# Transformer block: adaptive norms, sparse attention, matrix-memory branch, merge, feed-forward

A Trainium2 kernel in Tile, and a series of changes to it. Each change is traced through the code, then its result is given.

The kernel runs one block over 256 rows of width 2048. A projection's fp32 weight tile is usually loaded into tag `w`, rounded to a high part on ScalarE and reduced to a low remainder on VectorE, and TensorE adds three products of the high and low parts in PSUM. The input projections work through K in `GROUPS` of 3, 6 and 7 blocks, while a `Ticker` interleaves the modulation products over `w_ada`, whose chunks arrive by DMA in the tiles of `ring` or of tag `w` and are summed into `modc`. Data waits follow from the accesses to each tile; `behind` adds only NoSync ordering edges that bind the scheduler. Slots are limited to 7 for `w`, 4 each for `wh` and `wl`, 8 for `t2` and 4 banks in each PSUM pool.

## The inputs

The reference program's inputs, by name, type and shape:

~~~text
x: float32 [1, 256, 2048]
c: float32 [1, 2048]
w_ada: float32 [1, 2048, 12288]
b_ada: float32 [1, 12288]
w_in: float32 [1, 2048, 9760]
cmp_pe: float32 [1, 2, 32, 128]
cmp_w1: float32 [1, 2, 4096, 256]
cmp_w2: float32 [1, 2, 256, 128]
ml_conv_w: float32 [1, 4, 1024]
ml_conv_b: float32 [1, 1024]
ml_gate_b: float32 [1, 8]
ml_norm_g: float32 [1, 1024]
w_br_nsa: float32 [1, 1024, 2048]
w_br_ml: float32 [1, 1024, 2048]
w_o: float32 [1, 2048, 2048]
w_up: float32 [1, 2048, 11264]
ffn_conv_w: float32 [1, 3, 5632]
ffn_conv_b: float32 [1, 5632]
w_down: float32 [1, 5632, 2048]
ln_g: float32 [1, 2, 2048]
ln_b: float32 [1, 2, 2048]
~~~

## The kernel

This version passes the check below. Parts that the changes do not touch are left out, as marked.

~~~python
from contextlib import ExitStack
import concourse.bass as bass
import concourse.tile as tile
from concourse import mybir
from concourse._compat import with_exitstack
F32 = mybir.dt.float32
F32R = mybir.dt.float32r
AF = mybir.ActivationFunctionType
ALU = mybir.AluOpType
AX = mybir.AxisListType
PSUM = bass.MemoryType.PSUM
P = 128
S = 256
D = 2048
KD = D // P
H, G, HPG, HD = 8, 2, 4, 128
NCMP = 15
CMP_LEN, CMP_STRIDE = 32, 16
MH, MDV = 4, 256
DFF = 5632
KF = DFF // P
ALPHA = 2 ** 0.25
EPS = 1e-5
NEG = -1e30
SCALE = HD ** -0.5
NBLK = 24
NDOWN = 4 * 11
NEV = 100
GROUPS = (3, 6, 7)
STEPS = (((0, 1), (2, 3), (4,), (5,)), ((0, 1), (2, 3), (4, 5), (6,)))
PACE = ((28, 0.51), (54, 0.3), (96, 0.55))
FIRST = 2
HELD = 4
GR1, GR2 = 1.0, 0.5
UR = 0.5
NT2 = 8
RATES = (1.0, 0.75, 0.55)
WB = (7, 4, 4)
NU0, NU1 = 4, 1
NREST = 46
NIDLE = 12, 6
OFFB, OFFA, OFFN = (16, 48), 48, 64
MORD = (0, 2, 1, 3)
PTV = 2
YA = 2
AHEAD, AHEADMOD, FIRST2 = {6: (11, 12), 7: (13,), 8: (15,)}, 15, 3
ACOLS = 2596
AW = 392
A_MO, A_G, A_IF, A_V, A_MV = 0, 1024, 1048, 1056, 1568
(R_CW, R_CB, R_PE, R_NG, C_U, C_CADD, C_C01, C_SEL, C_ONE, R_N) = (
    0, 32, 40, 104, 112, 240, 272, 304, 336, 344)
R_ID, R_C, R_BADA, R_HEAD = 0, 128, 144, 240
R_FB, R_FN = 3 * KF, 4 * KF
class Chunks(list):
    def __getitem__(self, i):
        return list.__getitem__(self, i[1])
def order_b(gi):
    kn = GROUPS[gi]
    held, free = range(2 * HELD), range(2 * HELD, 2 * HELD + 8)
    if gi:
        parts = [(ks, g) for ks in STEPS[gi - 1] for g in ((free, held) if ks[-1] == kn - 1 and gi == 1 else (held, free))]
    else:
        parts = [([k], g) for ks in ((0, 1), (2,)) for g in (free, held) for k in ks]
    return [(b, ks) for ks, g in parts for b in g] + [(b, range(kn)) for b in range(16, NBLK)]
@with_exitstack
def build(ctx: ExitStack, tc: tile.TileContext, d, out, dbg=None):
    nc = tc.nc
    dbg = dbg or {}
    def dump(name, ap):
        if name in dbg:
            nc.sync.dma_start(dbg[name], ap)
    p0 = ctx.enter_context(tc.tile_pool(name="p0", bufs=1))
    wp = ctx.enter_context(tc.tile_pool(name="wp", bufs=1))
    psm = ctx.enter_context(tc.tile_pool(name="psm", bufs=4, space=PSUM))
    psa = ctx.enter_context(tc.tile_pool(name="psa", bufs=4, space=PSUM))
    head = p0.tile([P, R_HEAD], F32, name="head")
    prm = cst = p0.tile([P, R_N], F32, name="prm")
    nc.sync.dma_start(head, d["head"])
    epsc = p0.tile([P, 1], F32, name="epsc")
    nc.vector.memset(epsc, EPS)
    modc = p0.tile([P, 6, KD], F32, name="modc")
    parts = p0.tile([P, 2, KD, 2], F32, name="parts")
    st0 = p0.tile([P, 4, 6], F32, name="st_0", tag="st", bufs=2)
    xt = p0.tile([P, 2, D], F32, name="xt", tag="t16")
# ... lines 85 to 88 left out
    def mm(o, lhsT, rhs, start, stop):
        nc.tensor.matmul(o, lhsT, rhs, start=start, stop=stop)
    def t2(shape, name, dt=F32):
        return p0.tile(shape, dt, name=name, tag="t2", bufs=NT2)
    def bank(pool, name, dt=F32):
        return pool.tile([P, 512], dt, name=name, tag="b")
    def load(src, after=None):
        n = src.shape[-1]
        t = wp.tile([P, 1024], F32, name="w", tag="w", bufs=WB[0])
        ins = nc.sync.dma_start(t[:, :n], src)
        if after:
            behind(ins, after)
        return t
    lows, xlows, fresh, moved = [], [], [], []
    pairs, wides, blocks, added = {}, {}, [], []
    def behind(ins, other):
        tc.add_manual_dep(ins.ins, other.ins.name, mybir.DependencyInfo(
            mybir.DependencyClass.NoSync, mybir.DependencyReason.DATA), reason="order")
    def halves(off):
        return [wp.tile([P, 1024 + OFFN], F32R, name=nm, tag=nm, bufs=b)[:, off:off + 1024]
                for nm, b in (("wh", WB[1]), ("wl", WB[2]))]
    def load_split(src, off=0, t=None, after=None, n0=None):
        n = src.shape[-1]
        if t is None:
            t = load(src)
        wh, wl = halves(off)
        hi = nc.scalar.copy(wh[:, :n], t[:, :n])
        while moved:
            behind(moved.pop(0)(), hi)
        lows.append(nc.vector.tensor_sub(wl[:, :n], t[:, :n], wh[:, :n]))
        if after:
            behind(lows[-1], after)
        while added and n0 not in AHEAD[7]:
            behind(lows[-1], added.pop())
        pairs[n0] = hi, lows[-1]
        for nth, ns in AHEAD.items():
            if n0 in ns and nth in wides:
                behind(wides[nth], lows[-1])
        if n0 == AHEADMOD and blocks:
            behind(blocks[0], hi)
        if fresh:
            fresh[1] -= 1
            if fresh[1] < 0:
                behind(hi, fresh[0])
                fresh.clear()
        return wh, wl
    def split_into(t, hi, lo):
        nc.scalar.copy(hi, t)
        nc.vector.tensor_sub(lo, t, hi)
    def mm_b(ps, wh, wl, i, xt, k, start, stop):
        a, b = wh[:, i * P:(i + 1) * P], wl[:, i * P:(i + 1) * P]
        mm(ps, a, xt[:, k, 0, :], start, False)
        mm(ps, a, xt[:, k, 1, :], False, False)
        mm(ps, b, xt[:, k, 0, :], False, stop)
    def mm_a(ps, xt, k, t, wh, wl, start, stop):
        xh, xl = xt[:, k, 0, t * P:(t + 1) * P], xt[:, k, 1, t * P:(t + 1) * P]
        mm(ps, xh, wh, start, False)
        mm(ps, xh, wl, False, False)
        mm(ps, xl, wh, False, stop)
    def rstd_steps(var, out_ap, n, nm, after=None):
        t = p0.tile([P, 3, 8], F32, name="rs_" + nm, tag="rs", bufs=4)
        v, s, q = t[:, 0, :n], t[:, 1, :n], t[:, 2, :n]
        root = nc.scalar.activation(s, var, AF.Sqrt, bias=epsc)
        if after:
            behind(root, after)
        nc.vector.tensor_scalar(v, var, EPS, -0.5, op0=ALU.add, op1=ALU.mult)
        yield
# ... lines 156 to 164 left out
        yield
    def rstd(var, out_ap, n, nm, after=None):
        for _ in rstd_steps(var, out_ap, n, nm, after):
            pass
# ... lines 169 to 174 left out
    crow = p0.tile([P, D], F32, name="crow")
    for i in range(4):
        ps = bank(psm, "ps_c")
        for j in range(4):
            nc.tensor.transpose(ps[:, j * P:(j + 1) * P], cs[:, 4 * i + j:4 * i + j + 1].to_broadcast([P, P]),
                                ident)
        nc.scalar.copy(crow[:, i * 512:(i + 1) * 512], ps)
    ring, cyclic, wide, summed = [], [], [], []
    nc.vector.memset(parts, 0.0)
    def ada_chunk(m, k):
        if ring and ring[0] is None:
            ring.pop(0)
        elif ring:
            t = ring.pop(0)
            if cyclic:
                ring.append(t)
            r = (m * KD + k) * 2
            nth = len(wide)
            wide.append(nc.sync.dma_start(t.rearrange("p (i n) -> p i n", i=2),
                                          d["w_ada"][r:r + 2].rearrange("i p n -> p i n")))
            def products():
                ins = nc.vector.scalar_tensor_tensor(t, t, 1.0, crow, op0=ALU.mult, op1=ALU.mult,
                                                     accum_out=parts[:, row(m), k, 0:1])
                for order in (lows, summed):
                    if order:
                        behind(ins, order[-1])
                if nth in AHEAD:
                    wides[nth] = ins
                    for n in AHEAD[nth]:
                        if n in pairs:
                            behind(ins, pairs[n][1])
                while xlows:
                    behind(xlows.pop(0)(), ins)
            yield products, True
            return
        for i in range(2):
            t = load(d["w_ada"][(m * KD + k) * 2 + i])
            def products(t=t, i=i):
                ins = nc.vector.scalar_tensor_tensor(
                    t, t, 1.0, crow[:, i * 1024:(i + 1) * 1024], op0=ALU.mult, op1=ALU.mult,
                    accum_out=parts[:, row(m), k, i:i + 1])
                if lows:
                    behind(ins, lows[-1])
            yield products, i == 1
    def ada_cols(m, n, k0, k1, then=None):
        one = ring and ring[0] is not None
        for k in range(k0, k1):
            for i in range(n):
                for products, whole in ada_chunk(m + i, k):
                    if (k, i, whole) != (k1 - 1, n - 1, True):
                        yield products
        def last():
            products()
            o, v = modc[:, m:m + n, k0:k1], parts[:, row(m):row(m) + n, k0:k1, :]
            if not one:
                nc.vector.tensor_add(o, v[:, :, :, 0], v[:, :, :, 1])
            summed.append(nc.vector.tensor_add(o, v[:, :, :, 0] if one else o, bada[:, m:m + n, k0:k1]))
            added[:] = [summed[-1]] if ring and len(wide) > 4 else []
            if then:
                then()
        yield last
    def ada_rows(m, dst, c):
        yield from ada_cols(m, 1, 8 * c, 8 * c + 8)
        for _ in range(YA):
            yield
        for i in range(2):
            k = 8 * c + 4 * i
            ps = bank(psa, "ps_adar")
            for j in range(4):
                nc.tensor.transpose(ps[:, j * P:(j + 1) * P],
                                    modc[:, m, k + j:k + j + 1].to_broadcast([P, P]), ident)
            nc.scalar.copy(dst[:, k * P:(k + 4) * P], ps)
        yield
    def run_all(g):
        for f in g:
            if f:
                f()
    class Ticker:
        def __init__(self):
            self.q, self.credit, self.late = [], 0.0, []
        def add(self, g, front=False):
            self.q.insert(min(1, len(self.q)) if front else len(self.q), g)
        def flush(self):
            late, self.late = self.late, []
            for f in late:
                f()
# ... lines 261 to 272 left out
        def force(self):
            self.flush()
            f = next(self.q[0], 1)
            if f == 1:
                self.q.pop(0)
            elif f:
                f()
        def drain(self):
            self.flush()
            while self.q:
                run_all(self.q.pop(0))
            self.credit = 0.0
    tk = Ticker()
    gst = ExitStack()
    pg = gst.enter_context(tc.tile_pool(name="pg", bufs=1))
    def big(name, offset=0):
        t = p0.tile([P, 2 * KD * S + OFFN], F32R, name=name, tag="hT")[:, offset:offset + 2 * KD * S]
        return t.rearrange("p (k a b) -> p k a b", k=KD, a=2)
    hT = big("hT")
    nT = pg.tile([P, KD, S], F32, name="nT", tag="u16")
    def ln_stats(src, nm):
        st = p0.tile([P, 4, 6], F32, name="st_" + nm, tag="st", bufs=2)
        for c in range(4):
            nc.vector.bn_stats(st[:, c, :], src[:, c * 512:(c + 1) * 512])
        return ln_aggr(st, nm)
    def nmr(mv):
        nc.vector.tensor_scalar(mv[:, 1:2], mv[:, 0:1], mv[:, 2:3], -1.0, op0=ALU.mult, op1=ALU.mult)
    def ln_start(st, nm):
        mv = p0.tile([P, 3], F32, name="mv_" + nm, tag="mv", bufs=4)
        nc.vector.bn_aggr(mv[:, 0:2], st)
        steps = rstd_steps(mv[:, 1:2], mv[:, 2:3], 1, nm)
        next(steps)
        return mv, steps
    def ln_aggr(st, nm):
        mv, steps = ln_start(st, nm)
        for _ in steps:
            pass
        return mv
    mvx = []
    def normalise(t, c):
        v = xt[:, t, c * 512:(c + 1) * 512]
        nc.scalar.activation(v, v, AF.Identity, bias=mvx[t][:, 1:2], scale=mvx[t][:, 2:3])
    psx = {}
    def turn(p, t):
        if p not in psx:
            psx[p] = bank(psa, "ps_nT")
        for i in range(2):
            k = 2 * p + i
            nc.tensor.transpose(psx[p][:, (2 * i + t) * P:(2 * i + t + 1) * P],
                                xt[:, t, k * P:(k + 1) * P], ident)
    def turned(p):
        if p == 0:
            return nc.scalar.copy(nT[:, 1, :], psx.pop(p)[:, S:])
        return nc.scalar.copy(nT[:, 2 * p:2 * p + 2, :], psx.pop(p).rearrange("p (a b) -> p a b", a=2))
    psb = {}
    def idle(n, w, z):
        ps = bank(psm, "ps_i")
        for i in range(n):
            tc.keep_in_program_order(nc.tensor.matmul(ps, w, z, start=True, stop=True))
    def modulate_in(k0, k1):
        tmp = t2([P, 2, S], "hm")[:, :k1 - k0, :]
        for k in range(k0, k1):
            blocks.append(nc.scalar.activation(tmp[:, k - k0, :], nT[:, k, :], AF.Identity,
                                               bias=modc[:, 0, k:k + 1], scale=modc[:, 1, k:k + 1]))
        fresh[:] = [nc.scalar.copy(hT[:, k0:k1, 0, :], tmp), 3 if k0 == FIRST2 else 2]
        xlows.append(lambda: nc.vector.tensor_sub(hT[:, k0:k1, 1, :], tmp, hT[:, k0:k1, 0, :]))
    def modulate_one(k, src):
        tmp = t2([P, S], "hm1")
        for o in (hT[:, k, 0, :], tmp):
            nc.scalar.activation(o, src, AF.Identity, bias=modc[:, 0, k:k + 1], scale=modc[:, 1, k:k + 1])
        return lambda: nc.vector.tensor_sub(hT[:, k, 1, :], tmp, hT[:, k, 0, :])
    ready = [FIRST]
    def ada_mod(k0, k1):
        while k0 < k1:
            k = min(k0 + 2, k1)
            yield from ada_cols(0, 2, k0, k, lambda k0=k0, k=k: (modulate_in(k0, k), ready.append(k)))
            k0 = k
    adaA = pg.tile([P, 2, D], F32, name="adaA", tag="gates0")
    adas = [adaA[:, i, :] for i in range(2)]
    ast = ExitStack()
    pa = ast.enter_context(tc.tile_pool(name="pa", bufs=1))
    accQ = pa.tile([P, H, S], F32, name="accQ")
    accM = pa.tile([P, 8, S], F32, name="accM", tag="m8")
    early = [t.rearrange("p a b -> p (a b)") for t in (accQ, accM)]
    ring += [None, None, *adas, *early]
    zr = t2([P, 512], "zr", F32R)
    nc.gpsimd.memset(zr.bitcast(F32), 0.0)
    later = []
    def one_mod(k, low=lambda f: f()):
        yield from ada_cols(0, 2, k, k + 1, lambda: (low(modulate_one(k, nT[:, k, :])), ready.append(k + 1)))
    first, second, third = ada_cols(0, 2, 0, 1), one_mod(1, later.append), one_mod(2, later.append)
    splits = [halves(OFFB[i % 2]) for i in range(4)]
# ... lines 365 to 367 left out
    def high(n):
        nc.scalar.copy(splits[n][0], begun[n])
    def low(n):
        lows.append(nc.vector.tensor_sub(splits[n][1], begun[n], splits[n][0]))
    def opened(n, k, b0, w, x, end=False):
        for i in range(8):
            b = b0 + i
            mm(psb[b // 2][:, (b % 2) * S:(b % 2 + 1) * S], splits[n][w][:, i * P:(i + 1) * P], hT[:, k, x, :],
               not (k or w or x or b % 2), end and b % 2 == 1)
    idle(NIDLE[0], zr[:, :P], zr)
    with tc.manual_schedule(engines={mybir.EngineType.DVE, mybir.EngineType.Activation, mybir.EngineType.PE}):
# ... lines 379 to 392 left out
        for t in range(2):
            st = p0.tile([P, 4, 6], F32, name="st_x%d" % t, tag="st", bufs=2)
# ... lines 395 to 436 left out
        sums[1]()
        opened(1, 1, 8, 0, 0)
        low(1)
        later[0]()
        high(2)
        turned(3)
        opened(1, 1, 8, 1, 0)
        opened(1, 1, 8, 0, 1)
        for p in (6, 7):
            for t in range(2):
# ... lines 447 to 449 left out
            psb[p - 4] = bank(psa, "ps_b")
        sums[2]()
        high(3)
        splits.append(halves(OFFB[0]))
        high(4)
        low(2)
        opened(2, 0, 0, 0, 0)
        opened(2, 0, 0, 0, 1)
        opened(2, 0, 0, 1, 0)
        opened(3, 1, 0, 0, 0)
        opened(3, 1, 0, 0, 1)
        sums[3]()
        low(3)
        opened(4, 2, 8, 0, 0)
        opened(3, 1, 0, 1, 0)
        low(4)
        lows.append(later[1]())
        opened(4, 2, 8, 1, 0)
        opened(4, 2, 8, 0, 1, True)
    identr = pa.tile([P, P], F32R, name="identr")
    maskr = pa.tile([P, P], F32R, name="maskr")
    nc.vector.tensor_copy(identr, ident)
    accC = pa.tile([P, 4, S], F32, name="accC", tag="c4")
    KT = pa.tile([P, G, 2, 2, P], F32, name="KT")
    MV1 = MDV + 1
    projA = pa.tile([P, 2, ACOLS], F32, name="projA")
    mv1 = projA[:, :, A_MV:].rearrange("p t (h v) -> p t h v", v=MV1)
    nc.vector.memset(mv1[:, :, :, MDV:], 1.0)
    def conv():
        for b in range(8):
            cw = lambda j: prm[:, R_CW + 4 * b + j:R_CW + 4 * b + j + 1]
            y = t2([P, S], "cvt")
            nc.scalar.activation(y, accM[:, b, :], AF.Identity, bias=prm[:, R_CB + b:R_CB + b + 1],
                                 scale=cw(3))
            for j in (2, 1, 0):
                sh = 3 - j
                nc.vector.scalar_tensor_tensor(y[:, sh:], accM[:, b, :S - sh], cw(j), y[:, sh:],
                                               op0=ALU.mult, op1=ALU.add)
            nc.scalar.activation(accM[:, b, :], y, AF.Silu)
    kcT = pa.tile([P, 2, 32], F32, name="kcT")
    nc.gpsimd.memset(kcT, 0.0)
    vcm = pa.tile([48, 2, P], F32R, name="vcm")
    selr = pa.tile([36, 4], F32R, name="selr")
    def compress():
# ... lines 494 to 496 left out
        for kv in range(2):
            xe = pa.tile([P, 32, 2, 16], F32, name="xe", tag="xe")
# ... lines 499 to 523 left out
            else:
                gt = pa.tile([P, 2, 32], F32, name="gT0")
# ... lines 526 to 540 left out
    def dest_b(i):
        if i < 2:
            return accC[:, 2 * i:2 * i + 2, :], None
        if i < 4:
            return KT[:, i - 2].rearrange("p t w k -> p w t k"), "kt"
        if i < 8:
            return accQ[:, 2 * i - 8:2 * i - 6, :], None
        return accM[:, 2 * i - 16:2 * i - 14, :], None
    adaB = p0.tile([P, 2, D], F32, name="adaB", tag="t16")
    ring += [t[:, i, :] for i in range(2) for t in (adaA, adaB)]
    cyclic.append(1)
    gsig = pa.tile([P, 2, 24], F32, name="gsig")
    gview = gsig.rearrange("p t (h b) -> p t h b", b=3)
    so = projA[:, :, A_MO:A_MO + 1024]
    gb = pa.tile([P, 8], F32, name="gb")
    def load_rest():
        msk = t2([P, P], "msk")
        for ins in (nc.sync.dma_start(gb, d["ml_gate_b"][0:1, :].to_broadcast([P, 8])),
                    nc.sync.dma_start(prm, d["prm"]), nc.sync.dma_start(msk, d["msk"])):
            behind(ins, wide[-1])
        for ins in (nc.vector.tensor_copy(maskr, msk), nc.vector.tensor_copy(selr, sel4[0:36, 0:4])):
            behind(ins, lows[-1])
    gif = pa.tile([P, 2, 8], F32, name="gif")
    sm = pa.tile([P, 8, 2, 4], F32, name="sm")
    lf, mn, fc, uc, mc, em, den, rr = [sm[:, i] for i in range(8)]
    sc8 = pa.tile([P, 3, 16], F32, name="sc8")
    cadd = cst[:, C_CADD:C_CADD + 32].rearrange("p (t n) -> p t n", t=2)
    c01 = cst[:, C_C01:C_C01 + 32].rearrange("p (t n) -> p t n", t=2)
    def gate_steps(Pk, nTr):
# ... lines 570 to 608 left out
        for a, b, n in ((0, 0, S), (S, P, P)):
            hi, m = nTr[0:4, a:a + n], mT[:, b:b + n]
            nc.scalar.activation(hi, m, AF.Copy, scale=-1.0)
            nc.vector.scalar_tensor_tensor(nTr[32:36, a:a + n], m, -1.0, hi, op0=ALU.mult, op1=ALU.subtract)
        yield
        ps = bank(psa, "ps_sc")
# ... lines 615 to 621 left out
        nc.vector.tensor_tensor(Pf, Pf, sc8[:, 0, :, None].to_broadcast([P, 16, 16]), op=ALU.subtract)
        nc.scalar.activation(Pf, Pf, AF.Exp, scale=SCALE)
        nc.vector.tensor_reduce(sc8[:, 1, :], Pf, axis=AX.X, op=ALU.add)
        nc.vector.reciprocal(sc8[:, 1, :], sc8[:, 1, :])
# ... lines 626 to 629 left out
        for o in (0, 32):
            nc.scalar.copy(Pk[:, :, o:o + 16], Pf)
        nc.vector.tensor_sub(Pk[:, :, 16:32], Pf, Pk[:, :, 0:16])
        yield
    tiles = [0]
    def stream(src, width, per, off=0):
        for i in range(src.shape[0]):
            n = tiles[0]
            tiles[0] += 1
            cut = src[i][:, :width * per]
            if n > 4:
                t = load(cut, wide[-1] if ring else None)
                wh, wl = load_split(cut, off[i % 2], t, lows[-1] if n < 7 else None, n)
            else:
                wh, wl = splits[n]
            if n == NREST:
                load_rest()
            if n > 4:
                work()
            for i in range(per):
                yield wh[:, i * width:(i + 1) * width], wl[:, i * width:(i + 1) * width]
    wb, wa, wv = (stream(d[n], w, p, o) for n, w, p, o in (("w_in_b", P, 8, OFFB), ("w_in_a", AW, 2, (0, 0)),
                                                           ("w_in_v", 512, 2, (0, 0))))
    def need(k):
        while ready[-1] <= k:
            tk.force()
        while xlows:
            xlows.pop(0)()
    k0 = 0
    for gi, kn in enumerate(GROUPS):
        nxt = gi < len(GROUPS) - 1
        if nxt:
            for ks in STEPS[gi]:
                tk.add(ada_mod(k0 + kn + ks[0], k0 + kn + ks[-1] + 1))
        rate = None
        comp = []
        def work():
            if comp and next(comp[0], 1) is None:
                return
            comp.clear()
            pace = next(r for n, r in PACE if tiles[0] <= n)
            tk.tick((rate or pace) if nxt or c < 3 else GR2)
            if ring:
                tk.flush()
        c = 0
        first, lag = {}, []
        def catch_up():
            for args in lag:
                mm(*args)
            lag.clear()
        for b, ks in order_b(gi):
# ... lines 681 to 686 left out
            for k in ks:
# ... lines 688 to 695 left out
                if not new:
                    catch_up()
                    mm_b(o, wh, wl, 0, hT, k0 + k, opening, end)
                else:
                    mm(o, wh, hT[:, k0 + k, 0, :], opening, False)
                    mm(o, wl, hT[:, k0 + k, 0, :], False, False)
                    lag.append((o, wh, hT[:, k0 + k, 1, :], False, end))
            if b % 2 == 1 and ks[-1] == kn - 1 and not (whole and nxt):
                catch_up()
                del psb[j]
# ... lines 706 to 708 left out
                if gi == 0:
                    moved.append(lambda dst=dst, src=src: nc.scalar.copy(dst, src))
                elif whole:
                    nc.scalar.copy(dst, src)
                else:
                    nc.vector.tensor_add(dst, src, dst)
                if not nxt and b == 3:
                    ring.clear()
                    rate = GR1
                    comp.append(compress())
                    tk.add(ada_cols(3, 2, 0, KD))
                if not nxt and b == NBLK - 1:
                    conv()
        for c in range(6):
            pss = [bank(psm, "ps_a%d" % t) for t in range(2)]
            aw = AW if c < 4 else 512
            for k in range(k0, k0 + kn):
                need(k)
                wh, wl = next(wa if c < 4 else wv)
                if k or c:
                    for t in range(2):
                        mm_a(pss[t][:, :aw], hT, k, t, wh, wl, k == k0, k == k0 + kn - 1)
                else:
                    for x, w in ((0, wh), (1, wh), (0, wl)):
                        for t in range(2):
                            mm(pss[t][:, :aw], hT[:, k, x, t * P:(t + 1) * P], w, not x and w is wh, False)
                if not nxt and c in (3, 4) and (k - k0) % 3 == 2:
                    next(steps)
            for t in range(2):
                dst, src = projA[:, t, c * AW:(c + 1) * AW], pss[t][:, :aw]
                if c >= 4:
                    dst = mv1[:, t, 2 * c - 8:2 * c - 6, :MDV]
                    src = src.rearrange("p (h v) -> p h v", v=MDV)
                if gi == 0:
                    moved.append(lambda dst=dst, src=src: nc.scalar.copy(dst, src))
                else:
                    nc.vector.tensor_add(dst, src, dst)
            if not nxt:
                if c == 2:
                    while comp:
                        work()
                    Pk = pa.tile([P, 16, 48], F32R, name="Pk", tag="c4")
                    nTr = pa.tile([36, 384], F32R, name="nTr", tag="xe")
                    steps = gate_steps(Pk, nTr)
                    next(steps)
        k0 += kn
    dump("hT", hT.bitcast(F32))
    dump("accC", accC)
    dump("accQ", accQ)
    dump("projA", projA)
    def rows_gen(w, i0, tiles, xT, nm):
        pss = [bank(psm, "ps_%s%d" % (nm, t)) for t in range(2)]
        for i in range(tiles):
            wh, wl = load_split(w[i0 + i])
            for j in range(2):
                k = 2 * i + j
                for t in range(2):
                    mm_a(pss[t], xT, k, t, wh[:, j * 512:(j + 1) * 512], wl[:, j * 512:(j + 1) * 512],
                         k == 0, k == 2 * tiles - 1)
            yield
        yield pss
    def rows(w, i0, tiles, xT, rate, nm):
        for pss in rows_gen(w, i0, tiles, xT, nm):
            if pss is None:
                tk.tick(rate)
        return pss
    gates0 = pg.tile([P, OFFN + 2 * NU0 * 512], F32, name="gates0", tag="gates0")[:, OFFN:]
    gates0 = gates0.rearrange("p (u t n) -> p u t n", u=NU0, t=2)
    held = {}
    def fill_gen():
        for u in range(NU0 + NU1):
            for pss in rows_gen(d["w_mg"], u * 8, 8, hT, "mg"):
                if pss is None:
                    yield
            if u < NU0:
                for t in range(2):
                    nc.scalar.copy(gates0[:, u, t, :], pss[t])
            else:
                held[u] = pss
    filler = fill_gen()
    def fill(n, rate=RATES[0]):
        for _ in range(n):
            if next(filler, 1) is None:
                tk.tick(rate)
    y_nsaT = pg.tile([P, H, 2, S], F32R, name="y_nsaT", tag="u16")
    y_mlT = p0.tile([P, 8, 2, S], F32R, name="y_mlT", tag="t16")
    nev = [0]
    marks = {}
    def evac(dst, src):
        nev[0] += 1
        if nev[0] % NEV:
            return nc.scalar.copy(dst, src)
        nc.vector.tensor_copy(dst, src)
    def nsa_probs(g, t):
        Pt = []
        l8 = pa.tile([P, 4, 2], F32, name="l8", tag="l8", bufs=2)
        nm = pa.tile([P, 4, 2], F32, name="nm", tag="nm", bufs=2)
# ... lines 806 to 885 left out
    stm = pa.tile([P, MH, 2, 6], F32, name="stm")
    mvm = pa.tile([P, MH, 2, 2], F32, name="mvm")
    def ml_weights(h):
        ps = bank(psa, "ps_w")
        mm(ps[:, :384], selr[:, h:h + 1].to_broadcast([36, P]), nTr, True, False)
        mm(ps.rearrange("p (a b) -> p a b", a=2)[:, :, :P], maskr,
           identr[:, None, :].to_broadcast([P, 2, P]), False, True)
        W = t2([P, 384], "W%d" % h)
        nc.scalar.activation(W[:, :256], ps[:, :256], AF.Exp, bias=uc[:, 0, h:h + 1])
        nc.scalar.activation(W[:, 256:384], ps[:, 256:384], AF.Exp, bias=uc[:, 1, h:h + 1])
        ps = bank(psa, "ps_S")
        mm(ps[:, 0:256], accM[:, 4 + h, 0:P], accM[:, h, :], True, True)
# ... lines 898 to 900 left out
    def ml_num(h, W):
        pn = [bank(psa, "ps_n") for _ in range(2)]
        mm(pn[0][:, :MV1], W[:, 0:P], mv1[:, 0, h], True, True)
        mm(pn[1][:, :MV1], W[:, P:2 * P], mv1[:, 0, h], True, False)
        mm(pn[1][:, :MV1], W[:, 2 * P:3 * P], mv1[:, 1, h], False, True)
        for t in range(2):
            nc.scalar.copy(num[:, h, t], pn[t][:, :MDV])
            nc.vector.tensor_copy(den[:, t, h:h + 1], pn[t][:, MDV:MV1])
        for t in range(2):
            nc.vector.bn_stats(stm[:, h, t, :], num[:, h, t, :])
            nc.vector.bn_aggr(mvm[:, h, t, :], stm[:, h, t, :])
    def ml_norm():
        nc.vector.scalar_tensor_tensor(rr, den, -1.0, den, op0=ALU.mult, op1=ALU.max)
        nc.vector.tensor_tensor(rr, rr, em, op=ALU.max)
        nc.vector.reciprocal(rr, rr)
        vr = pa.tile([P, 2, 4], F32, name="vr")
        rs = pa.tile([P, 2, 4], F32, name="rs2")
        nc.vector.tensor_mul(vr, rr, rr)
        nc.vector.tensor_mul(vr, vr, mvm[:, :, :, 1].rearrange("p h t -> p t h"))
        rstd(vr.rearrange("p t h -> p (t h)"), rs.rearrange("p t h -> p (t h)"), 8, "ml", marks["last"])
        nc.vector.tensor_mul(rs, rs, rr)
        nc.vector.scalar_tensor_tensor(vr, rs, -1.0, mvm[:, :, :, 0].rearrange("p h t -> p t h"),
                                       op0=ALU.mult, op1=ALU.mult)
        for h in range(MH):
            if h:
                yield
            for t in range(2):
                nc.scalar.activation(num[:, h, t, :], num[:, h, t, :], AF.Identity,
                                     bias=vr[:, t, h:h + 1], scale=rs[:, t, h:h + 1])
                nc.vector.tensor_mul(num[:, h, t, :], num[:, h, t, :],
                                     so[:, t, h * MDV:(h + 1) * MDV])
    def ml_out(h):
        ps = bank(psa, "ps_yT")
        for c in range(2):
            for t in range(2):
                nc.tensor.transpose(ps[:, (2 * c + t) * P:(2 * c + t + 1) * P],
                                    num[:, h, t, c * P:(c + 1) * P], ident)
        for c in range(2):
            ng = prm[:, R_NG + 2 * h + c:R_NG + 2 * h + c + 1]
            src, hi = ps[:, c * S:(c + 1) * S], y_mlT[:, 2 * h + c, 0, :]
            nc.scalar.activation(hi, src, AF.Copy, scale=ng)
            nc.vector.scalar_tensor_tensor(y_mlT[:, 2 * h + c, 1, :], src, ng, hi,
                                           op0=ALU.mult, op1=ALU.subtract)
    def ml_outs():
        for h in range(MH):
            yield
            ml_out(h)
    Ws, Pts = [], {}
    def probs(g, t):
        Pts[g, t] = nsa_probs(g, t)
    def outs(g, t, beside=iter(())):
        for _ in nsa_out(g, t, Pts.pop((g, t))):
            next(beside, None)
            fill(1)
    with tc.manual_schedule(engines={mybir.EngineType.PE}):
# ... lines 956 to 959 left out
        for h in range(MH):
            Ws.append(ml_weights(h))
            fill(1)
        probs(0, 0)
        fill(2)
        num = pa.tile([P, MH, 2, MDV], F32, name="num", tag="m8")
        for h in range(MH):
            ml_num(h, Ws[h])
            if h % 2:
                fill(h // 2 + 1)
        probs(0, 1)
        fill(3)
        outs(0, 0)
        probs(1, 0)
        fill(2)
        outs(0, 1)
        fill(1)
        probs(1, 1)
        fill(2)
        norm = ml_norm()
        outs(1, 0, norm)
        run_all(norm)
        fill(2)
        outs(1, 1, ml_outs())
        fill(1)
        fill(8 * (NU0 + NU1))
    dump("y_nsaT", y_nsaT.bitcast(F32))
    dump("y_mlT", y_mlT.bitcast(F32))
    ast.close()
    mst = ExitStack()
    pm = mst.enter_context(tc.tile_pool(name="pm", bufs=1))
    g1 = pm.tile([P, D], F32, name="g1")
    for c in (1, 0):
        tk.add(ada_rows(2, g1, c), True)
    mgT = pm.tile([P, KD, 2, S], F32R, name="mgT")
    def turn_merged(c, tmps):
        for t in range(2):
            ps = bank(psa, "ps_mT")
            for i in range(4):
                nc.tensor.transpose(ps[:, i * P:(i + 1) * P], tmps[t][:, i * P:(i + 1) * P], ident)
            src = ps.rearrange("p (i s) -> p i s", i=4)
            hi, lo = [mgT[:, 4 * c:4 * c + 4, h, t * P:(t + 1) * P] for h in range(2)]
            nc.scalar.copy(hi, src)
            nc.vector.tensor_sub(lo, src, hi)
    def sigmoids(dst, src):
        for t in range(2):
            ins = nc.scalar.activation(dst[t], src[t], AF.Sigmoid)
            if dst[t] is src[t]:
                behind(ins, marks["last"])
        return dst
    def gate_tiles():
        return [pm.tile([P, 512], F32, name="gt", tag="gt", bufs=6) for _ in range(2)]
# ... lines 1012 to 1037 left out
    xz = p0.tile([P, 2, D], F32, name="xz", tag="t16")
    lnr = pg.tile([P, 2, D], F32, name="lnr", tag="u16")
    def load_x():
        for t in range(2):
            nc.sync.dma_start(xz[:, t, :], d["x"][t * P:(t + 1) * P, :])
    def load_ln(dst, i):
        nc.sync.dma_start(dst[:, 0, :], d["ln_g"][i:i + 1, :].to_broadcast([P, D]))
        nc.sync.dma_start(dst[:, 1, :], d["ln_b"][i:i + 1, :].to_broadcast([P, D]))
# ... lines 1046 to 1061 left out
    def residual(*args):
        for _ in residual_steps(*args):
            pass
    def proj_rows(xT, kn, w, base, grow, first, st, hold, rate, nm, hooks=()):
        n = 0
        hooks = dict(hooks)
# ... lines 1068 to 1128 left out
    def scaled(mv, t, c, lg):
        z = xz[:, t, c * 1024:(c + 1) * 1024]
        nc.vector.scalar_tensor_tensor(z, z, mv[:, 0:1], lg[:, c * 1024:(c + 1) * 1024],
                                       op0=ALU.subtract, op1=ALU.mult)
    def shifted(mv, t, c0, c1, lb, acc=None):
        z = xz[:, t, c0:c1]
        nc.vector.scalar_tensor_tensor(z, z, mv[:, 2:3], lb[:, c0:c1], op0=ALU.mult, op1=ALU.add,
                                       accum_out=acc)
    st = [p0.tile([P, 8, 6], F32, name="st1_%d" % t, tag="st1_%d" % t) for t in range(2)]
    hold1 = big("hold1", OFFA)
    hold0 = pg.tile([P, OFFN + KD * 256], F32R, name="hold0", tag="gates0")[:, OFFA:OFFA + KD * 256]
    hold0 = hold0.rearrange("p (k a n) -> p k a n", a=2, n=256)
    def hold_o(c, k, m):
        if c == 0 and k < KD // 2:
            if k < 4:
                g = [wp.tile([P, 1024], F32R, name="gw", tag="w", bufs=WB[0]) for _ in range(m // 2)]
                g = [x[:, i:i + 512] for x in g for i in (0, 512)]
            else:
                g = [pm.tile([P, 512], F32R, name="gh", tag="gt", bufs=6) for _ in range(m)]
            g = [x.rearrange("p (a n) -> p a n", a=2) for x in g]
            return Chunks(v[:, 0] for v in g), Chunks(v[:, 1] for v in g)
        h = hold1[:, k:k + m] if c else hold0[:, k - KD // 2:k - KD // 2 + m]
        return h[:, :, 0], h[:, :, 1]
    fin0, fin1 = proj_rows(mgT, KD, d["w_o"], 0, g1, True, st, hold_o, RATES[2], "o",
                     ((2, turn_late), (4, load_x), (12, lambda: load_ln(lnr, 0)), (22, tk.drain)))
    zi = pm.tile([P, 512], F32R, name="zi", tag="gt", bufs=6)
    nc.gpsimd.memset(zi.bitcast(F32), 0.0)
    psi = bank(psm, "ps_i")
    def wait(n):
        for _ in range(n):
            tc.keep_in_program_order(nc.tensor.matmul(psi, zi[:, :P], zi, start=True, stop=True))
    n2 = pg.tile([P, OFFN + 2 * D], F32, name="n2", tag="gates0")[:, OFFN:]
    n2 = n2.rearrange("p (t n) -> p t n", t=2)
    h2T = big("h2T")
    sqs = [p0.tile([P, 12], F32, name="sq%d" % t) for t in range(2)]
    nc.gpsimd.memset(sqs[1][:, 5:6], 0.0)
    mv2 = [p0.tile([P, 3], F32, name="mv_n%d" % t, tag="mv", bufs=4) for t in range(2)]
    def first_norm(t, c, mv, wide):
        sq = sqs[t]
        shifted(mv, t, c * 512, (c + wide) * 512, lnr[:, 1, :], sq[:, c:c + 1])
        if c == 0:
            nc.vector.tensor_scalar(sq[:, 8:9], sq[:, 0:1], -1.0 / (wide * 512), None, op0=ALU.mult)
    def squares(t, c, wide):
        sq, o = sqs[t], n2[:, t, c * 512:(c + wide) * 512]
        nc.scalar.activation(o, xz[:, t, c * 512:(c + wide) * 512], AF.Square,
                             bias=sq[:, 8:9], accum_out=sq[:, 4 + c:5 + c])
# ... lines 1175 to 1195 left out
    def second_norm(t, c0, c1):
        m = mv2[t]
        z, o = xz[:, t, c0:c1], n2[:, t, c0:c1]
        if t == 0:
            nc.scalar.activation(o, z, AF.Identity, bias=m[:, 1:2], scale=m[:, 2:3])
        else:
            nc.vector.tensor_scalar(o, z, m[:, 0:1], m[:, 2:3], op0=ALU.subtract, op1=ALU.mult)
# ... lines 1203 to 1205 left out
    def early_split(after=None):
        n = len(ews)
        ews.append(load_split(d["w_up"][n], t=raws[n] if n < 6 else None, after=after))
    def exact(q, t, i):
        k = 4 * q + i
        mm(acc[t], tmps[q, t][:, i, :], raws[k // 2][:, k % 2 * 512:(k % 2 + 1) * 512], k == 0, False)
    def turn2(q, t):
        psn[q, t] = bank(psa, "ps_n2")
        for i in range(4):
            k = 4 * q + i
            nc.tensor.transpose(psn[q, t][:, i * P:(i + 1) * P], n2[:, t, k * P:(k + 1) * P], ident)
    def modulated(q, t, engine, ks=range(4)):
        if (q, t) not in tmps:
            tmps[q, t] = t2([P, 4, P], "hm")
        for i in ks:
            k = 4 * q + i
            x, o = psn[q, t][:, i * P:(i + 1) * P], tmps[q, t][:, i, :]
            if engine is nc.vector:
                nc.vector.tensor_scalar(o, x, modc[:, 4, k:k + 1], modc[:, 3, k:k + 1], op0=ALU.mult, op1=ALU.add)
            else:
                nc.scalar.activation(o, x, AF.Identity, bias=modc[:, 3, k:k + 1], scale=modc[:, 4, k:k + 1])
    def part(q, t, a):
        return h2T[:, 4 * q:4 * q + 4, a, t * P:(t + 1) * P]
    def high_part(q, t):
        nc.scalar.copy(part(q, t, 0), tmps[q, t])
    def low_part(q, t):
        nc.vector.tensor_sub(part(q, t, 1), tmps.pop((q, t)), part(q, t, 0))
    def products(q, t, lo, ks=range(4)):
        for k in [4 * q + i for i in ks]:
            wh, wl = [w[:, k % 2 * 512:(k % 2 + 1) * 512] for w in ews[k // 2]]
            x = h2T[:, k, lo, t * P:(t + 1) * P]
            if lo:
                mm(acc[t], x, wh, False, k == KD - 1)
            else:
                mm(acc[t], x, wh, k == 0, False)
                mm(acc[t], x, wl, False, False)
# ... lines 1242 to 1343 left out
    pf = ctx.enter_context(tc.tile_pool(name="pf", bufs=1))
    KH = KF // 2
    uTt = pf.tile([P, KH, 2, S], F32R, name="uTt")
    g2 = pf.tile([P, D], F32, name="g2")
    lnr2 = pf.tile([P, 2, D], F32, name="lnr2")
    padu = pf.tile([P, OFFA], F32, name="padu")
    hold2 = pf.tile([P, KH - KD, 2, 256], F32R, name="hold2")
    ffn = pf.tile([P, R_FN], F32, name="ffn")
# ... lines 1352 to 1394 left out
    st3 = [p0.tile([P, 8, 6], F32, name="st3_%d" % t, tag="st1_%d" % t) for t in range(2)]
    hold3 = big("hold3", OFFA)
    def hold(c, k, m):
        if c == 0:
            return None
        h = hold3[:, k:k + m] if k < KD else hold2[:, k - KD:k - KD + m]
        return h[:, :, 0], h[:, :, 1]
    fin, = proj_rows(uTt, KH, d["w_down"], NDOWN, g2, False, st3, hold, 0, "d")
    lg, lb = lnr2[:, 0, :], lnr2[:, 1, :]
    def store(t, c0, c1):
        nc.sync.dma_start(out[t * P:(t + 1) * P, c0:c1], xz[:, t, c0:c1])
    with tc.manual_schedule(engines={mybir.EngineType.DVE, mybir.EngineType.Activation, mybir.EngineType.PE}):
        mv0 = p0.tile([P, 3], F32, name="mv_p", tag="mv", bufs=4)
# ... lines 1408 to 1442 left out
def _pack_rows(w):
    import numpy as np
    K = w.shape[0]
    r = [_pack_a(w[:, :1536], 512)]
    kp = -(-K // 512) * 512
    t = np.zeros((kp, 512), w.dtype)
    t[:K] = w[:, 1536:]
    t = t.reshape(kp // 512, 4, P, 2, 256).transpose(3, 0, 2, 1, 4)
    r.append(np.ascontiguousarray(t).reshape(-1, P, 1024))
    return np.concatenate(r)
def _pack_b(w, kn):
    K, N = w.shape
    a = w.reshape(K // (P * kn), kn, P, N // P, P)
    return a.transpose(3, 0, 2, 1, 4)
def _pack_u(w, cw, per):
    import numpy as np
    K, N = w.shape
    a = w.reshape(K // P, P, N // cw, cw).transpose(2, 0, 1, 3).reshape(-1, per, P, cw)
    return np.ascontiguousarray(a.transpose(0, 2, 1, 3)).reshape(-1, P, per * cw)
def _pack_a(w, cw):
    import numpy as np
    K, N = w.shape
    a = w.reshape(K // (2 * P), 2, P, N // cw, cw).transpose(3, 0, 2, 1, 4)
    return np.ascontiguousarray(a).reshape(N // cw * (K // (2 * P)), P, 2 * cw)
# ... lines 1467 to 1535 left out
def kernel(**inputs):
# ... lines 1537 to 1543 left out
    for name, a in pack(inputs).items():
        arrays["in_%s_dram" % name] = a
        args[name] = nc.dram_tensor("in_%s_dram" % name, a.shape, _mybir.dt.from_np(a.dtype),
                                    kind="ExternalInput").ap()
    o = nc.dram_tensor("out_0_dram", (S, D), _mybir.dt.float32, kind="ExternalOutput").ap()
# ... lines 1549 to 1553 left out
~~~

## The check

Each version is built for the chip and then run in the instruction-level simulator with its race detector on. The run must end, and the outputs must be finite and agree with the reference within bounds. A version can fail by a data race (a PSUM bank conflict among them), a semaphore race, a deadlock, NaN or inf, wrong values, a read of memory that it has not written, or a refusal by the build. The simulator fills memory that was never written with NaN and refuses most reads of bytes that still belong to an earlier tile. Tile gives a tile its slot at its first write; tiles of one tag take their slots in the order in which the code first writes them, while other ready work may be reordered; a deadlock over slots is found when the kernel is built.

## Change 1, to the kernel above

~~~diff
--- before.py
+++ after.py
@@ -43,7 +43,7 @@
 MORD = (0, 2, 1, 3)
 PTV = 2
 YA = 2
-AHEAD, AHEADMOD, FIRST2 = {6: (11, 12), 7: (13,), 8: (15,)}, 15, 3
+AHEAD, AHEADMOD, FIRST2 = {6: (11, 12), 8: (15,)}, 15, 3
 ACOLS = 2596
 AW = 392
 A_MO, A_G, A_IF, A_V, A_MV = 0, 1024, 1048, 1056, 1568
@@ -118,14 +118,6 @@
         lows.append(nc.vector.tensor_sub(wl[:, :n], t[:, :n], wh[:, :n]))
         if after:
             behind(lows[-1], after)
-        while added and n0 not in AHEAD[7]:
-            behind(lows[-1], added.pop())
-        pairs[n0] = hi, lows[-1]
-        for nth, ns in AHEAD.items():
-            if n0 in ns and nth in wides:
-                behind(wides[nth], lows[-1])
-        if n0 == AHEADMOD and blocks:
-            behind(blocks[0], hi)
         if fresh:
             fresh[1] -= 1
             if fresh[1] < 0:
@@ -189,7 +181,6 @@
             if cyclic:
                 ring.append(t)
             r = (m * KD + k) * 2
-            nth = len(wide)
             wide.append(nc.sync.dma_start(t.rearrange("p (i n) -> p i n", i=2),
                                           d["w_ada"][r:r + 2].rearrange("i p n -> p i n")))
             def products():
@@ -198,11 +189,6 @@
                 for order in (lows, summed):
                     if order:
                         behind(ins, order[-1])
-                if nth in AHEAD:
-                    wides[nth] = ins
-                    for n in AHEAD[nth]:
-                        if n in pairs:
-                            behind(ins, pairs[n][1])
                 while xlows:
                     behind(xlows.pop(0)(), ins)
             yield products, True
~~~

The change drops key 7 from `AHEAD` and removes from `load_split` and `ada_chunk` every ordering edge built from `added`, `pairs`, `wides` and `blocks`. Two things are to be checked: whether the first writes to the slots of tags `w`, `wh`, `wl` and `t2` can all proceed under the edges that remain, and whether each `products` is ordered with the DMAs that fill and refill its `ring` tile.

The `behind` calls that stay in this path put a `moved` copy behind `hi`, `lows[-1]` behind `after`, `hi` behind `fresh[0]`, a product behind `lows[-1]` and `summed[-1]`, an `xlows` subtraction behind its product, and a load behind `wide[-1]`. Each time the first argument was just traced and the second was traced earlier. `behind(wides[nth], lows[-1])` and `behind(blocks[0], hi)`, which set an older instruction behind a newer one, are deleted. Tiles and slot counts (7, 4, 4, 8) are untouched, and a tag's next slot goes only to its next tile in code order. Every order that the kernel's larger edge set allowed is therefore still allowed.

`ada_chunk` traces the DMA into `t` and then yields `products`, which reads and writes that `t`. While `ring` holds tiles, `work()` ends in `tk.flush()`; `force` begins with it, and the cyclic `ring` has four tiles, so a refill comes four chunks later. These waits come from accesses to `t`. The Trainium skill's page "DMA: Bandwidth & Descriptors" says that the full count of 16 means the data landed.

Verdict: it passes the check.

Result: the version passed the check.

## Change 2, to the kernel above

This one passes the check and is taken as given; a later change starts from it.

~~~diff
--- before.py
+++ after.py
@@ -43,7 +43,7 @@
 MORD = (0, 2, 1, 3)
 PTV = 2
 YA = 2
-AHEAD, AHEADMOD, FIRST2 = {6: (11, 12), 7: (13,), 8: (15,)}, 15, 3
+AHEAD, AHEADMOD, FIRST2 = {6: (11, 12), 8: (15,)}, 15, 3
 ACOLS = 2596
 AW = 392
 A_MO, A_G, A_IF, A_V, A_MV = 0, 1024, 1048, 1056, 1568
@@ -118,7 +118,7 @@
         lows.append(nc.vector.tensor_sub(wl[:, :n], t[:, :n], wh[:, :n]))
         if after:
             behind(lows[-1], after)
-        while added and n0 not in AHEAD[7]:
+        while added:
             behind(lows[-1], added.pop())
         pairs[n0] = hi, lows[-1]
         for nth, ns in AHEAD.items():
@@ -725,13 +725,8 @@
             for k in range(k0, k0 + kn):
                 need(k)
                 wh, wl = next(wa if c < 4 else wv)
-                if k or c:
-                    for t in range(2):
-                        mm_a(pss[t][:, :aw], hT, k, t, wh, wl, k == k0, k == k0 + kn - 1)
-                else:
-                    for x, w in ((0, wh), (1, wh), (0, wl)):
-                        for t in range(2):
-                            mm(pss[t][:, :aw], hT[:, k, x, t * P:(t + 1) * P], w, not x and w is wh, False)
+                for t in range(2):
+                    mm_a(pss[t][:, :aw], hT, k, t, wh, wl, k == k0, k == k0 + kn - 1)
                 if not nxt and c in (3, 4) and (k - k0) % 3 == 2:
                     next(steps)
             for t in range(2):
@@ -917,7 +912,7 @@
         rs = pa.tile([P, 2, 4], F32, name="rs2")
         nc.vector.tensor_mul(vr, rr, rr)
         nc.vector.tensor_mul(vr, vr, mvm[:, :, :, 1].rearrange("p h t -> p t h"))
-        rstd(vr.rearrange("p t h -> p (t h)"), rs.rearrange("p t h -> p (t h)"), 8, "ml", marks["last"])
+        rstd(vr.rearrange("p t h -> p (t h)"), rs.rearrange("p t h -> p (t h)"), 8, "ml", marks["probs"])
         nc.vector.tensor_mul(rs, rs, rr)
         nc.vector.scalar_tensor_tensor(vr, rs, -1.0, mvm[:, :, :, 0].rearrange("p h t -> p t h"),
                                        op0=ALU.mult, op1=ALU.mult)
@@ -977,8 +972,8 @@
         probs(1, 1)
         fill(2)
         norm = ml_norm()
+        next(norm)
         outs(1, 0, norm)
-        run_all(norm)
         fill(2)
         outs(1, 1, ml_outs())
         fill(1)
~~~

## Change 3, to the kernel above

~~~diff
--- before.py
+++ after.py
@@ -118,7 +118,7 @@
         lows.append(nc.vector.tensor_sub(wl[:, :n], t[:, :n], wh[:, :n]))
         if after:
             behind(lows[-1], after)
-        while added and n0 not in AHEAD[7]:
+        while added:
             behind(lows[-1], added.pop())
         pairs[n0] = hi, lows[-1]
         for nth, ns in AHEAD.items():
~~~

The change drops the guard on `AHEAD[7]`, so any tile's low subtraction, tile 13's included, may be placed behind the sum in `added`, while `AHEAD` keeps key 7. Two things are to be checked: whether the edges joining tile 13's subtraction, `summed[-1]` and `wides[7]` are free of a cycle, and whether the subtractions of tiles 11, 12 and 15 stay acyclic with `wides[6]` and `wides[8]`.

The two `one_mod` generators take `wide[0]` to `wide[3]`, so `ada_mod(3, 5)` owns chunks 4 to 7. `work()` runs once per tile from tile 5 and feeds the `Ticker` 0.51; eight calls through tile 12 give 4.08, four steps. The fourth step is `last`: it traces product 7, then the sum, and fills `added`. The next split is tile 13. Its low subtraction goes behind the sum, and the `AHEAD` loop then puts `wides[7]` behind that subtraction. The sum reads the `parts` that product 7 accumulates. The subtraction waits for the sum, the sum for product 7, and product 7 for the subtraction.

Tiles 11 and 12 were split before the sum existed, and `wides[8]` lies outside it, so their edges close no circle of their own.

Tile 13's subtraction is the next first write of `wl`, so no later one can run. Tiles 13 to 19 keep all seven `w` slots, and tile 20's load waits. Tile 13 serves c = 2 and c = 3, whose two `pss` pairs keep the four `psm` banks from c = 4.

Verdict: it deadlocks.

Result: the version deadlocked.

~~~text
DeadlockException: Deadlock detected!
Tile xe_2536 (needed by I-2537, InstMemset from kernel.py::499) is waiting for a slot of tag 'xe' (without tag= or offset=, a tile's tag is its name) of pool 'pa' (bufs=1); all of that tag's slots are held by xe_2172.
Tile w_840 (needed by I-841, InstDMACopy from kernel.py::98) is waiting for a slot of tag 'w' (without tag= or offset=, a tile's tag is its name) of pool 'wp' (bufs=7); all of that tag's slots are held by w_669, w_689, w_713, w_733, w_755, w_775, w_801.
Tile ps_a0_711 (needed by I-721, InstMatmult from kernel.py::90) is waiting for a slot of tag 'b' of pool 'psm' (bufs=4); all of that tag's slots are held by ps_a0_639, ps_a0_681, ps_a1_640, ps_a1_682.
If the tiles on a line above must be live at the same time, raise bufs= for their tag or give some of them another tag.
[cut]
~~~

## Change 4, to the kernel above

~~~diff
--- before.py
+++ after.py
@@ -43,7 +43,7 @@
 MORD = (0, 2, 1, 3)
 PTV = 2
 YA = 2
-AHEAD, AHEADMOD, FIRST2 = {6: (11, 12), 7: (13,), 8: (15,)}, 15, 3
+AHEAD, AHEADMOD, FIRST2 = {6: (11, 12), 8: (15,)}, 15, 3
 ACOLS = 2596
 AW = 392
 A_MO, A_G, A_IF, A_V, A_MV = 0, 1024, 1048, 1056, 1568
@@ -118,7 +118,7 @@
         lows.append(nc.vector.tensor_sub(wl[:, :n], t[:, :n], wh[:, :n]))
         if after:
             behind(lows[-1], after)
-        while added and n0 not in AHEAD[7]:
+        while added:
             behind(lows[-1], added.pop())
         pairs[n0] = hi, lows[-1]
         for nth, ns in AHEAD.items():
~~~

The change removes key 7 from `AHEAD` together with the guard that kept tile 13's low subtraction from being placed behind the sum in `added`. Two things are to be checked: whether the edges among the low subtractions, `summed[-1]`, `wides[6]` and `wides[8]` are free of a cycle, and whether the `wl` and `w` slots can still be released while a subtraction waits for that sum.

`ada_mod(3, 5)` owns chunks 4 to 7, and `work()` adds 0.51 per tile from tile 5, so its fourth step falls in tile 12's call (4.08) and fills `added`. Tile 13's low subtraction is then placed behind the sum. Key 7 is gone, so product 7 is never stored in `wides`; its subtraction edge is `lows[-1]` when traced, tile 12's. `wides[6]` stands behind tiles 11 and 12, which were split before the sum. Tile 15's subtraction precedes `wides[8]`, which is not one of the sum's four products. The order is subtractions 11 and 12, products 6 and 7, the sum, subtractions 13 to 15, product 8. No remaining line reads `AHEAD[7]`.

While tile 13's subtraction waits, its `w` tile and the next loads occupy slots, but products 6 and 7 read ring tiles and need no new `w` slot. The `wl` slot it wants was tile 9's, freed by matmuls of c = 0 on `hT` blocks 0 and 1. Those blocks do not come from this sum. The sum therefore runs, the subtraction follows, and both slots are released.

Verdict: it passes the check.

Result: the version passed the check.

## Change 5, on top of change 2

~~~diff
--- before.py
+++ after.py
@@ -43,7 +43,7 @@
 MORD = (0, 2, 1, 3)
 PTV = 2
 YA = 2
-AHEAD, AHEADMOD, FIRST2 = {6: (11, 12), 8: (15,)}, 15, 3
+AHEAD, AHEADMOD, FIRST2 = {6: (11, 12), 7: (13,), 8: (15,)}, 15, 3
 ACOLS = 2596
 AW = 392
 A_MO, A_G, A_IF, A_V, A_MV = 0, 1024, 1048, 1056, 1568
@@ -118,7 +118,7 @@
         lows.append(nc.vector.tensor_sub(wl[:, :n], t[:, :n], wh[:, :n]))
         if after:
             behind(lows[-1], after)
-        while added:
+        while added and n0 not in AHEAD[7]:
             behind(lows[-1], added.pop())
         pairs[n0] = hi, lows[-1]
         for nth, ns in AHEAD.items():
~~~

The change restores key 7 in `AHEAD` and the guard that keeps tile 13's low subtraction from taking the sum in `added`. Two things are to be checked: whether the edge placing `wides[7]` behind tile 13's subtraction is free of a cycle with `summed[-1]`, and whether a sum left in `added` at tile 13 can be placed before a later tile's subtraction without a cycle through `wides[8]`.

Chunks 4 to 7 belong to `ada_mod(3, 5)`. Eight calls of `work()` at 0.51, tiles 5 to 12, make 4.08, so product 7 and its sum are traced in tile 12's call, and `wides[7]` is set when tile 13 is split. At n0 = 13 the guard finds 13 in `AHEAD[7]` and leaves `added` alone, so tile 13's subtraction gets no edge to the sum. The `AHEAD` loop puts `wides[7]` behind that subtraction. The sum reads the `parts` of product 7. The order is subtraction 13, product 7, sum, with nothing leading back.

Tile 14 is not in `(13,)`, so its subtraction pops the waiting sum and is placed behind it. The fifth step, product 8, falls in tile 14's call (5.1 credits) and is traced behind `lows[-1]`, tile 14's. Tile 15 finds `added` empty and puts `wides[8]` behind its own subtraction. Product 8 belongs to the next sum, for k = 5 and 6, so the first sum does not wait for it. The chain runs sum, subtraction 14, subtraction 15, product 8, and ends there.

Verdict: it passes the check.

Result: the version passed the check.
